# A change to a kernel

A Trainium2 kernel in Tile for eight cores. Each change is traced through the code before it is run; then its result is given, and at the end why.

## The inputs

From the reference program:

~~~python
D_MODEL = 1024
BATCH = 1
SEQ = 128
DEPTH = 2
DEC_BATCH = 1
DEC_SEQ = 512
PAST_LEN = 128
GRID_W = 64
POOL_WINDOWS = (2, 4, 8, 16)
POOL_GROUPS = 4
POOL_CH = D_MODEL // 16
POOL_WIDTH = POOL_GROUPS * POOL_CH
FNET_HEADS = 4
FNET_CH = D_MODEL // 16
FNET_WIDTH = FNET_HEADS * FNET_CH
ATTN_HEADS = 4
QK_DIM = D_MODEL // 16
V_DIM = 2 * QK_DIM
Q_WIDTH = ATTN_HEADS * 2 * QK_DIM
ATTN_WIDTH = ATTN_HEADS * V_DIM
IN_WIDTH = POOL_WIDTH + FNET_WIDTH + 2 * Q_WIDTH + ATTN_WIDTH
MIX_WIDTH = POOL_WIDTH + FNET_WIDTH + ATTN_WIDTH
IN_SPLITS = (POOL_WIDTH, POOL_WIDTH + FNET_WIDTH, POOL_WIDTH + FNET_WIDTH + Q_WIDTH, POOL_WIDTH + FNET_WIDTH + 2 * Q_WIDTH)
D_FF = 2816
N_MOD = 9
ROPE_BASE = 10000.0
ROPE_AXIS_DIM = QK_DIM // 2
Q_BLOCK = 128
ATTN_SCALE = QK_DIM ** -0.5
EPS = 1e-6
kernel_name = 'hybrid_pool_fourier_diffattn_prefix_step'
_drawn_inputs = setup_float32
def setup_float32(seed: int = 0) -> dict:
    key = jax.random.key(0)
    ks = jax.random.split(key, 25)
    def nrm(i, shape, s):
        return jax.random.normal(ks[i], shape, jnp.float32) * s
    return {
        'x_prompt': nrm(0, (BATCH, SEQ, D_MODEL), 1.0),
        'x_sample': nrm(1, (DEC_BATCH, DEC_SEQ, D_MODEL), 1.0),
        'cache_k': nrm(2, (DEC_BATCH, DEPTH, PAST_LEN, ATTN_HEADS, 2 * QK_DIM), 1.0),
        'cache_v': nrm(3, (DEC_BATCH, DEPTH, PAST_LEN, ATTN_HEADS, V_DIM), 1.0),
        'c': nrm(4, (DEC_BATCH, D_MODEL), 1.0),
        'c_ctx': nrm(5, (D_MODEL,), 1.0),
        'norm_g': 1.0 + nrm(6, (DEPTH, 3, D_MODEL), 0.1),
        'ada_w': nrm(7, (DEPTH, D_MODEL, N_MOD * D_MODEL), 0.5 * D_MODEL ** -0.5),
        'ada_b': nrm(8, (DEPTH, N_MOD * D_MODEL), 0.02),
        'ffn1_wi': nrm(9, (DEPTH, D_MODEL, 2 * D_FF), D_MODEL ** -0.5),
        'ffn1_wo': nrm(10, (DEPTH, D_FF, D_MODEL), D_FF ** -0.5),
        'ffn2_wi': nrm(11, (DEPTH, D_MODEL, 2 * D_FF), D_MODEL ** -0.5),
        'ffn2_wo': nrm(12, (DEPTH, D_FF, D_MODEL), D_FF ** -0.5),
        'w_in': nrm(13, (DEPTH, D_MODEL, IN_WIDTH), D_MODEL ** -0.5),
        'w_out': nrm(14, (DEPTH, MIX_WIDTH, D_MODEL), MIX_WIDTH ** -0.5),
        'q_norm_g': 1.0 + nrm(15, (DEPTH, QK_DIM), 0.1),
        'k_norm_g': 1.0 + nrm(16, (DEPTH, QK_DIM), 0.1),
        'lam_q1': nrm(17, (DEPTH, QK_DIM), 0.1),
        'lam_k1': nrm(18, (DEPTH, QK_DIM), 0.1),
        'lam_q2': nrm(19, (DEPTH, QK_DIM), 0.1),
        'lam_k2': nrm(20, (DEPTH, QK_DIM), 0.1),
        'attn_out_g': 1.0 + nrm(21, (DEPTH, V_DIM), 0.1),
        'pool_w': nrm(22, (DEPTH, POOL_GROUPS, POOL_CH, POOL_CH), POOL_CH ** -0.5),
        'pool_scale': 1.0 + nrm(23, (DEPTH, POOL_WIDTH), 0.1),
        'fnet_w': nrm(24, (DEPTH, FNET_HEADS, FNET_CH, FNET_CH), FNET_CH ** -0.5),
    }
def setup_float32(seed=0):
    import zlib
    import numpy as np
    out = dict(_drawn_inputs(seed))
    spreads = {}
    factors = {'q_norm_g': 5.733,
     'lam_q1': 8.0,
     'lam_k1': 7.757,
     'lam_q2': 2.868,
     'lam_k2': 8.0,
     'attn_out_g': 2.683,
     'pool_scale': 2.994}
    for name, (base, spread) in spreads.items():
        noise = np.random.default_rng([zlib.crc32(name.encode()), seed]).standard_normal(out[name].shape)
        drawn = base * np.exp(spread * noise) if base else spread * noise
        out[name] = jnp.asarray(drawn.astype(out[name].dtype))
    for name, factor in factors.items():
        out[name] = (out[name] * factor).astype(out[name].dtype)
    return out
def setup_inputs():
    return {k: jnp.asarray(v).astype(jnp.bfloat16) for k, v in setup_float32(0).items()}
~~~

## The kernel

This version passes the check below. Parts that the changes do not touch are left out, as marked.

~~~python
import math
import numpy as np
import ml_dtypes
import concourse.bass as bass
from concourse import mybir
from concourse.kernels.custom_comms.mesh import tile_mesh_allgather_device, tile_mesh_alltoall_device
BF = mybir.dt.bfloat16
F32 = mybir.dt.float32
ALU = mybir.AluOpType
ACTF = mybir.ActivationFunctionType
AX = mybir.AxisListType
GROUPS = [list(range(8))]
# ... lines 13 to 19 left out
P_, S0, S1 = 0, 1, 2
STREAMS = [(512, 128, 1, 0), (0, 256, 2, 1), (256, 256, 2, 1)]
FT = [(0, 128), (128, 128), (256, 96)]
# ... lines 23 to 39 left out
def _tables():
# ... lines 41 to 67 left out
    ac = np.zeros((8, 64, 128))
    for r in range(8):
        for L in (512, 128):
            if r < 4:
                m1, m2 = pool(L, (2, 4, 8, 16)[r]), np.zeros((L, L))
            else:
                m1, m2 = dft(L)
# ... lines 75 to 93 left out
    return dict(cos=_bf(cos), sin=_bf(sin), rotT=_bf(rot.T), big=_bf(big), small=_bf(small), ac=_bf(ac),
                mask=mask, sel=sel, blk=_bf(blk), ident=_bf(np.eye(128)))
def kernel(tc, ins, outs):
    nc = tc.nc
    V, S, P, T, SY = nc.vector, nc.scalar, nc.gpsimd, nc.tensor, nc.sync
# ... lines 99 to 102 left out
    with ExitStack() as es:
# ... lines 104 to 106 left out
        py = es.enter_context(tc.psum_pool(name="py", bufs=2))
        pm = es.enter_context(tc.psum_pool(name="pm", bufs=2))
        es.enter_context(tc.manual_schedule(engines={ET.PE, ET.Activation, ET.DVE, ET.SP, ET.Pool}))
        def wt(shape, name, dt=BF):
            return wp.tile(shape, dt, name=name)
        def at(shape, name, dt=BF, bufs=None):
            return ap.tile(shape, dt, name=name) if bufs is None else ap.tile(shape, dt, name=name, bufs=bufs)
        def zt():
            return pz.tile([128, 2, 512], F32, name="zt")
        def yt(shape=(128, 512), dt=F32):
            return py.tile(list(shape), dt, name="yt")
        def mt(shape=(128, 512), dt=F32):
            return pm.tile(list(shape), dt, name="mt")
# ... lines 120 to 122 left out
        def mm(*a, **k):
            last[0] = T.matmul(*a, **k)
        def load(out, in_, gate=None):
            d = SY.dma_start(out=out, in_=in_)
            g = last[0] if gate is None else gate
            if g is not None and gate is not False:
# ... lines 129 to 131 left out
        warm = wt([128, 1], "warm")
        V.memset(warm[:], 0.0)
        S.activation(warm[:], warm[:], ACTF.Silu)
        cond_raw = wt([128, 2], "cond_raw")
        S.dma_start(out=cond_raw[:, 0:1], in_=ins["c_ctx"][:].rearrange("(p o) -> p o", o=1))
        S.dma_start(out=cond_raw[:, 1:2], in_=ins["c"][:, :].rearrange("o p -> p o"))
        adas = [[None] * 3 for _ in range(2)]
        def load_ada(l, g, gate=None):
            a, b = ADA[g]
            adas[l][g] = wp.tile([128, (b - a) * 128], BF, name=f"ada{g}")
            load(adas[l][g][:], ins["ada_w"][l, :, a * 128:b * 128], gate)
        load_ada(0, 0, False)
        ident = wt([128, 128], "ident")
        load(ident[:], con["ident"][:, :], False)
# ... lines 146 to 154 left out
        def load_wi(l, which, j, gate=None):
            if j == 0:
                wi[l, which] = wt([128, 8, 2, FC], f"wi{which}")
            src = ins[f"ffn{which}_wi"]
            load(wi[l, which][:, :, j, :], src[l, :, bass.ds(pid * FC + j * FF, FC)].rearrange("(k p) f -> p k f", p=128),
                 gate)
        def load_wo(l, which, gate=None):
            o = wt([128, 3, D], f"wo{which}")
            so = ins[f"ffn{which}_wo"]
            load(o[:, 0:2, :], so[l, 0:256, :].rearrange("(k p) f -> p k f", p=128), gate)
            load(o[0:96, 2, :], so[l, 256:352, :], gate)
            wo[l, which] = o
# ... lines 167 to 171 left out
        S.activation(cond[:], cond_raw[:], ACTF.Silu)
        mods = [wt([128, 72, 2], f"mods{l}", F32) for l in range(2)]
        ownm = [wt([128, 9, 2], f"ownm{l}", F32) for l in range(2)]
# ... lines 175 to 178 left out
        def ada_mm(l, g):
            a, b = ADA[g]
            n = (b - a) * 2
            ps = mt((128, n))
            for i in range(b - a):
                mm(ps[:, 2 * i:2 * i + 2], adas[l][g][:, i * 128:(i + 1) * 128], cond[:], start=True, stop=True)
            part = at([128, n], f"adpart{g}", F32, bufs=1)
            r = V.tensor_copy(part[:], ps[:])
            rc = at([128, 8, n], f"adrecv{g}", F32, bufs=1)
            bcast(rc[:], part[:], "R p f -> S p R f", "ada")
            adrc[l, g] = rc
            return r
        def ada_post(l, g):
            a, b = ADA[g]
            rc = adrc[l, g]
            mv = mods[l][:, a:b, :]
            r = V.tensor_reduce(mv.rearrange("p g c -> p (g c)"), rc[:].rearrange("p r f -> p f r"), axis=AX.X, op=ALU.add)
            V.tensor_tensor(mv, mv, adab[l][:, a:b].unsqueeze(2).to_broadcast([128, b - a, 2]), op=ALU.add)
            m0, m1 = a // 8, b // 8
            V.tensor_copy(ownm[l][:, m0:m1, :].unsqueeze(2),
                          mv.rearrange("p (m k) c -> p m k c", k=8)[:, :, bass.ds(pid, 1), :])
            for s in range(3):
                if m0 <= 3 * s + 1 < m1:
# ... lines 202 to 209 stand in the diff
        hT = [wt([128, 8, HO[i] + n + 2 * t], f"hT{i}") for i, (_, n, t, _c) in enumerate(STREAMS)]
        yrecv = [wt([128, 8, n], f"yrecv{i}") for i, (_, n, t, _c) in enumerate(STREAMS)]
        msgs, sqs = [None] * 3, [None] * 3
        def norm_sq(ci):
            c0, n, t, c = STREAMS[ci]
            msgs[ci] = at([128, n + 2 * t], f"msg{ci}", bufs=1)
            sqs[ci] = at([128, n], f"sq{ci}", bufs=1)
            S.activation(sqs[ci][:], xT[:, c0:c0 + n], ACTF.Square)
        def norm_msg(l, s, ci):
            c0, n, t, c = STREAMS[ci]
            return V.tensor_scalar(msgs[ci][:, 0:n], xT[:, c0:c0 + n], gmod[l][:, s, c:c + 1], None, op0=ALU.mult)
        def norm_ss(ci):
            c0, n, t, c = STREAMS[ci]
            ps = mt((128, t))
            for i in range(t):
                mm(ps[:, i:i + 1], sqs[ci][:, i * 128:(i + 1) * 128], ones[:], start=True, stop=True)
            hl = msgs[ci][:, n:n + 2 * t].rearrange("p (t j) -> p t j", j=2)
            V.tensor_copy(hl[:, :, 0], ps[:])
            V.tensor_tensor(hl[:, :, 1], ps[:], hl[:, :, 0], op=ALU.subtract)
        def norm_send(l, s, ci):
            if ci == P_:
                V.tensor_copy(hT[P_][:, :, 0:2], mods[l][:, 24 * s:24 * s + 8, :])
            bcast(hT[ci][:, :, HO[ci]:], msgs[ci][:], "R p f -> S p R f", f"h{ci}")
        def norm_a(l, s, ci):
            norm_sq(ci)
            norm_msg(l, s, ci)
        def norm_b(l, s, ci):
            norm_ss(ci)
            norm_send(l, s, ci)
        def newton(out, x, shape):
# ... lines 240 to 242 left out
            V.tensor_scalar(out[:].bitcast(I32), sh[:], -1, 0x5F3759DF, op0=ALU.mult, op1=ALU.add)
            for _ in range(2):
                V.scalar_tensor_tensor(a[:], out[:], -0.5, out[:], op0=ALU.mult, op1=ALU.mult)
                V.tensor_tensor(a[:], a[:], x[:], op=ALU.mult)
                V.scalar_tensor_tensor(out[:], a[:], 1.5, out[:], op0=ALU.add, op1=ALU.mult)
        def rstd_a(ci, dve=False):
            _, n, t, _c = STREAMS[ci]
            ss = at([128, t], f"ss{ci}", F32)
            r = V.tensor_reduce(ss[:], hT[ci][:, :, HO[ci] + n:].rearrange("p r (t j) -> p t r j", j=2), axis=AX.XY,
                                op=ALU.add)
            V.tensor_scalar(ss[:], ss[:], 1.0 / D, EPS, op0=ALU.mult, op1=ALU.add)
            rs = at([128, t], f"rs{ci}", F32)
            if dve:
                newton(rs, ss, [128, t])
            else:
                P.tensor_tensor(rs[:], ss[:], neghalf[:, 0:t], op=ALU.pow)
            return rs, r
        def rstd_b(ci, rs, width):
            _, n, t, _c = STREAMS[ci]
            rb = at([128, t], f"rb{ci}")
            V.tensor_copy(rb[:], rs[:])
            ps = mt((128, n))
            for i in range(t):
                mm(ps[:, i * 128:(i + 1) * 128], rb[:, i:i + 1].to_broadcast([128, 128]), ident[:], start=True, stop=True)
            rT = at([128, width], f"rT{ci}", bufs=1)
            S.activation(rT[:, 0:n], ps[:], ACTF.Copy)
            return rT
        cbs = {}
        def ffn(l, s, ci, first=False):
            c0, n, t, c = STREAMS[ci]
            which = 1 if s == 0 else 2
            w = wi[l, which]
            h = hT[ci]
            pr = ci == P_
            off = HO[ci]
            if pr:
                cbs[l, s] = wt([128, 3, 2, 2], f"cb{which}", F32)
            cb = cbs[l, s]
# ... lines 281 to 354 stand in the diff
            pend[2]()
# ... lines 356 to 365 stand in the diff
                    for f in fs:
                        f0, fm = FT[f]
                        mm(banks[b][:, i * n:(i + 1) * n], wo[l, which][0:fm, f, d * 128:(d + 1) * 128], gs[f][0:fm, :],
                           start=f == 0 and i == 0, stop=f == 2 and i == nd - 1)
            for b in range(len(banks)):
                yb(b, (0, 1))
# ... lines 372 to 381 stand in the diff
        def residual(l, s, ci, y):
            c0, n, t, c = STREAMS[ci]
            dst = fin[ci][:] if l == 1 and s == 2 else xT[:, c0:c0 + n]
            V.scalar_tensor_tensor(dst, y, ownm[l][:, 3 * s + 2, c:c + 1], xT[:, c0:c0 + n], op0=ALU.mult, op1=ALU.add)
# ... lines 386 to 396 stand in the diff
            ps = mt((128, t, 128), BF)
            for i in range(t):
                T.transpose(ps[:, i, :], fin[ci][:, i * 128:(i + 1) * 128], ident[:])
            V.tensor_copy(tm[:], ps[:])
            full = ap.tile([128, t, 8, 128], BF, name=f"full{ci}", tag=f"snd{ci}", bufs=1)
            bcast(full[:], tm[:], "R p t f -> S p t R f", f"h{ci}")
            fv = full[:].rearrange("p t r f -> p t (r f)")
            if ci == P_:
                SY.dma_start(out=outs[0][0, :, :], in_=fv[:, 0, :])
            else:
                SY.dma_start(out=outs[1][0, c0:c0 + n, :].rearrange("(t p) f -> p t f", p=128), in_=fv)
        wqk, wvu, wuo, woo, kraw, vraw, polw, fnew, pscl = {}, {}, {}, {}, {}, {}, {}, {}, {}
        def load_win(l):
            a = wt([128, 8, 2, 128], "wqk_")
            b = wt([128, 8, 192], "wvu_")
            win = ins["w_in"]
            def cols(first, n, scale, sh=0):
                base = ((pid >> 1) & 3) * scale + first if sh else pid * scale + first
                return win[l, :, bass.ds(base, n)].rearrange("(k p) f -> p k f", p=128)
# ... lines 416 to 419 left out
            wqk[l], wvu[l] = a, b
        def load_small(l):
            kraw[l] = wt([128, 128], "kraw_")
            vraw[l] = wt([128, 128], "vraw_")
            load(kraw[l][:], ins["cache_k"][0, l, :, 0, :])
            load(vraw[l][:], ins["cache_v"][0, l, :, 0, :])
# ... lines 426 to 428 left out
            load(polw[l][:], ins["pool_w"][l, bass.ds(pid & 3, 1), :, :].rearrange("o c d -> (o c) d"))
            load(fnew[l][:], ins["fnet_w"][l, bass.ds(pid & 3, 1), :, :].rearrange("o c d -> (o c) d"))
            load(pscl[l][:], ins["pool_scale"][l, bass.ds((pid & 3) * 64, 64)].rearrange("(p o) -> p o", o=1))
        def load_wout(l):
# ... lines 433 to 437 left out
        cosT, sinT = wt([128, 512], "cosT"), wt([128, 512], "sinT")
        rotT, blk = wt([128, 128], "rotT"), wt([128, 2], "blk")
        big, small = wt([128, 4, 1024], "big"), wt([128, 256], "small")
        ac = wt([64, 128], "ac")
        mask, sel = wt([64, 2], "mask", F32), wt([128, 2], "sel", F32)
        lamv = wt([128, 4, 2, 64], "lamv")
        def own(name):
            c = con[name]
            if len(c.shape) == 3:
                return c[bass.ds(pid, 1), :, :].rearrange("o p f -> (o p) f")
            return c[bass.ds(pid, 1), :, :, :].rearrange("o p t f -> (o p) t f")
        def load_tabs():
            load(rotT[:], con["rotT"][:, :])
            load(blk[:], con["blk"][:, :])
            load(ac[:], own("ac"))
            load(mask[:], own("mask"))
            load(sel[:], own("sel"))
            load(small[:], own("small"))
        def load_lam():
            for j, nm in enumerate(("lam_q1", "lam_k1", "lam_q2", "lam_k2")):
                load(lamv[:, j, :, :], ins[nm][:, :].partition_broadcast(128))
        lp = wt([128, 2, 2, 64], "lp", F32)
        lame = wt([128, 2, 2], "lame", F32)
        neglam = wt([128, 2], "neglam", F32)
        def prep_lam_a():
            for j in range(2):
                V.tensor_tensor(lp[:, j, :, :], lamv[:, 2 * j, :, :], lamv[:, 2 * j + 1, :, :], op=ALU.mult)
            V.tensor_reduce(lame[:], lp[:], axis=AX.X, op=ALU.add)
        def prep_lam_b():
            S.activation(lame[:], lame[:], ACTF.Exp)
            for l in range(2):
                V.scalar_tensor_tensor(neglam[:, l:l + 1], lame[:, 1, l:l + 1], -LAM_INIT[l], lame[:, 0, l:l + 1],
                                       op0=ALU.add, op1=ALU.subtract)
        coskq = wt([128, 2, 384], "coskq")
        sinkq = wt([128, 2, 384], "sinkq")
# ... lines 473 to 494 stand in the diff
            V.tensor_scalar(wsel[:], polw[l][:], mask[:, 0:1], None, op0=ALU.mult)
# ... lines 496 to 521 stand in the diff
            c0, n, t, c = STREAMS[ci]
            mc = mixc[l]
            h = hT[ci]
            pr = ci == P_
            off = HO[ci]
            rs, _ = rstd_a(ci)
            if pr:
                mc["cb"] = wt([128, 2, 2], "cbm_", F32)
                mc["kP"] = wt([128, 128], "kP_")
                mc["vP"] = wt([128, 192], "vP_")
                mc["q"] = wt([128, 320], "q_")
            cb = mc["cb"]
            nq = 128
# ... lines 535 to 540 stand in the diff
            for k in range(8):
                mm(zk, wqk[l][:, k, 1, :], h[:, k, 0:off + n], start=k == 0, stop=k == 7)
            for k in range(8):
                mm(zq, wqk[l][:, k, 0, :], h[:, k, 0:off + n] if pr else hq[:, k, :], start=k == 0, stop=k == 7)
            w = n + nq
            rT = rstd_b(ci, rs, w)
            V.tensor_copy(rT[:, n:w], rT[:, 0:n] if pr else rT[:, bass.ds(half * 128, 128)])
            if pr:
                zv = z[:, 0:260].rearrange("p (j f) -> p j f", j=2)
                V.tensor_copy(cb[:], zv[:, :, 0:2])
            tq = at([128, w], "hn_t", F32)
            if pr:
                V.tensor_tensor(tq[:].rearrange("p (j f) -> p j f", j=2), zv[:, :, 2:130],
                                rT[:].rearrange("p (j f) -> p j f", j=2), op=ALU.mult)
            else:
                V.tensor_tensor(tq[:], z[:, 0:w], rT[:], op=ALU.mult)
            sq = at([128, w], "hn_sq")
            S.activation(sq[:, 0:n], tq[:, 0:n], ACTF.Square, bias=cb[:, 0, c:c + 1])
            S.activation(sq[:, n:w], tq[:, n:w], ACTF.Square, bias=cb[:, 1, c:c + 1])
            yield
            z2 = yt((128, t, 192))
            for i in range(t):
                for k in range(8):
                    mm(z2[:, i, :], h[:, k, off + i * 128:off + (i + 1) * 128], wvu[l][:, k, :], start=k == 0, stop=k == 7)
            nt = t + 1
            ps = mt((128, nt, 2))
            for i in range(nt):
                mm(ps[:, i, :], sq[:, i * 128:(i + 1) * 128], blk[:], start=True, stop=True)
            ms = at([128, nt, 2], "hn_ms", F32)
            V.tensor_scalar(ms[:], ps[:], 1.0 / 64, EPS, op0=ALU.mult, op1=ALU.add)
            rr = at([128, nt, 2], "hn_rr")
            P.tensor_tensor(rr[:], ms[:], neghalf[:, 0:2 * nt].rearrange("p (a b) -> p a b", b=2), op=ALU.pow)
            for i in range(t):
                dst = mc["vP"][:] if pr else mc["vv"][:, 1 + (ci - 1) * 2 + i, :]
                V.scalar_tensor_tensor(dst, z2[:, i, :], rs[:, i:i + 1], mc["cvu"][:, c, :], op0=ALU.mult, op1=ALU.add)
            yield
            px = mt((128, w))
            for i in range(nt):
                for a in range(2):
                    mm(px[a * 64:a * 64 + 64, i * 128:(i + 1) * 128], rr[:, i, a:a + 1].to_broadcast([128, 64]), ident[:],
                       start=True, stop=True)
            qn = at([128, w], "hn_qn")
            V.scalar_tensor_tensor(qn[:, 0:n], tq[:, 0:n], cb[:, 0, c:c + 1], px[:, 0:n], op0=ALU.add, op1=ALU.mult)
            V.scalar_tensor_tensor(qn[:, n:w], tq[:, n:w], cb[:, 1, c:c + 1], px[:, n:w], op0=ALU.add, op1=ALU.mult)
            if pr:
                V.tensor_scalar(mc["kP"][:], qn[:, 0:n], mc["kg"], None, op0=ALU.mult)
                V.tensor_scalar(mc["q"][:, 256:320], qn[:, bass.ds(half * 64 + 128, 64)], mc["qg"][:], None, op0=ALU.mult)
                yield
                return
            yield
            rp = mt((128, w))
            mm(rp[:, 0:n], mc["rk"][:], qn[:, 0:n], start=True, stop=True)
            mm(rp[:, n:w], mc["rq"][:], qn[:, n:w], start=True, stop=True)
            m1 = at([128, w], "hn_m1", bufs=1)
            V.tensor_tensor(m1[:], qn[:], coskq[:, ci - 1, :], op=ALU.mult)
            m2 = at([128, w], "hn_m2", bufs=1)
            V.tensor_tensor(m2[:], rp[:], sinkq[:, ci - 1, :], op=ALU.mult)
            k0 = 128 + (ci - 1) * 256
            V.tensor_tensor(mc["kT"][:, k0:k0 + 256], m1[:, 0:n], m2[:, 0:n], op=ALU.add)
            q0 = (ci - 1) * 128
            V.tensor_tensor(mc["q"][:, q0:q0 + 128], m1[:, n:w], m2[:, n:w], op=ALU.add)
            yield
        urecv = wt([64, 8, 640], "urecv")
        orecv = wt([128, 8, 320], "orecv")
        def umix(l, pr):
            mc = mixc[l]
            n = 128 if pr else 512
            ps = yt()
            for j in range(2):
                if pr:
                    mm(ps[j * 64:j * 64 + 64, 0:128], mc["vP"][:, 128:192], small[:, j * 128:(j + 1) * 128], start=True,
                       stop=True)
                else:
                    for i in range(4):
                        mm(ps[j * 64:j * 64 + 64, :], mc["vv"][:, 1 + i, 128:192], big[:, i, j * 512:(j + 1) * 512],
                           start=i == 0, stop=i == 3)
            st = at([128, n], f"ust{n}", bufs=1)
            S.activation(st[:], ps[:, 0:n], ACTF.Copy)
            yield
            ps = yt()
            mm(ps[0:64, 0:n], mc["ast"][:], st[:], start=True, stop=True)
            um = at([64, n], f"um{n}", bufs=1)
            S.activation(um[:], ps[0:64, 0:n], ACTF.Copy, scale=mc["sc"][:])
            bcast(urecv[:, :, 512:640] if pr else urecv[:, :, 0:512], um[:], "R p f -> S p R f", "mu")
            yield
        def attend(l, q0, m, pr):
            mc = mixc[l]
            kT, q = mc["kP"] if pr else mc["kT"], mc["q"]
# ... lines 629 to 632 left out
            for c in range(2):
                sc = zt()[:].rearrange("p a b -> p (a b)")
# ... lines 635 to 679 left out
            tp = mt((128, 128), BF)
            T.transpose(tp[:, 0:m], on[0:m, :], ident[0:m, 0:m])
            om = at([128, m], f"om{tag}")
            V.tensor_scalar(om[:], tp[:, 0:m], mc["og"][:], None, op0=ALU.mult)
            bcast(orecv[:, :, q0:q0 + m], om[:], "R p f -> S p R f", "mo")
            yield
        def newcache(l):
            mc = mixc[l]
            tp = mt((128, 128), BF)
            T.transpose(tp[:], mc["kP"][:], ident[:])
            kv = at([128, 128], "kv", bufs=1)
            V.tensor_scalar(kv[:], tp[:], sel[:, 0:1], None, op0=ALU.mult)
            V.scalar_tensor_tensor(kv[:], mc["vP"][:, 0:128], sel[:, 1:2], kv[:], op0=ALU.mult, op1=ALU.add)
            kr = wt([128, 8, 128], f"kvrecv{l}")
            bcast(kr[:], kv[:], "R p f -> S p R f", "kv")
            return kr
        def store_cache(l, kr):
            v = kr[:].rearrange("p (h s) f -> p h s f", s=2)
            SY.dma_start(out=outs[2][0, l, :, :, :], in_=v[:, :, 0, :])
            SY.dma_start(out=outs[3][0, l, :, :, :], in_=v[:, :, 1, :])
        def mix_out(l, ci):
            c0, n, t, c = STREAMS[ci]
            y = yt()
            for r in range(8):
                mm(y[:, 0:n], wuo[l][:, r, :], urecv[:, r, c0:c0 + n], start=r == 0, stop=False)
            yield
            q0 = {P_: 256, S0: 0, S1: 128}[ci]
            for h in range(4):
                mm(y[:, 0:n].rearrange("p (s j) -> p s j", s=2), woo[l][:, h, :], orecv[:, 2 * h:2 * h + 2, q0:q0 + n // 2],
                   start=False, stop=h == 3)
            residual(l, 1, ci, y[:, 0:n])
            yield
        def drive(gen, hooks):
            for i, _ in enumerate(gen):
                for f in hooks.get(i, ()):
                    f()
        def nx(g):
            return lambda: next(g, None)
        def L(f, *a):
            return lambda: f(*a)
        def run(g):
            for _ in g:
                pass
        def xpose(t):
            tp = mt((128, 128), BF)
            T.transpose(tp[:], xs_raw[:, t, :] if t < 4 else xp_raw[:], ident[:])
            V.tensor_copy(xT[:, t * 128:(t + 1) * 128], tp[:])
        xpose(4)
        tp = mt((128, 6), BF)
        T.transpose(tp[:], vec_raw[0:6, :], ident[0:6, 0:6])
        V.tensor_copy(vec[:, 0:6], tp[:])
        tp = mt((128, 72), BF)
        T.transpose(tp[:], adab_raw[0][:], ident[0:72, 0:72])
        V.tensor_copy(adab[0][:], tp[:])
        norm_sq(P_)
        g0 = ada_mm(0, 0)
        load_wi(0, 1, 0, g0)
        norm_ss(P_)
        for t in range(4):
            xpose(t)
        norm_sq(S0)
        norm_sq(S1)
        ada_post(0, 0)
        g1 = norm_msg(0, 0, P_)
        norm_send(0, 0, P_)
        load_wi(0, 1, 1, g1)
        norm_msg(0, 0, S0)
        norm_ss(S0)
        norm_send(0, 0, S0)
        norm_msg(0, 0, S1)
        norm_ss(S1)
        norm_send(0, 0, S1)
        def load_vecs():
            for j, nm in enumerate(("q_norm_g", "k_norm_g")):
                for hlf in range(2):
                    load(vec_raw[6 + 2 * j:8 + 2 * j, hlf * 64:hlf * 64 + 64], ins[nm][:, :])
            load(vec_raw[10:12, :], ins["attn_out_g"][:, :])
            load(adab_raw[1][:], ins["ada_b"][1, :].rearrange("(g p) -> g p", p=128))
        def prep_vec():
            tp = mt((128, 12), BF)
            T.transpose(tp[:], vec_raw[:], ident[0:12, 0:12])
            V.tensor_copy(vec[:, 6:12], tp[:, 6:12])
            tp = mt((128, 72), BF)
            T.transpose(tp[:], adab_raw[1][:], ident[0:72, 0:72])
            V.tensor_copy(adab[1][:], tp[:])
        def load_rope():
            load(cosT[:], con["cos"][:, :])
# ... lines 767 to 842 stand in the diff
            next(a0)
            next(a0)
            if l == 0:
                norm_b(1, 0, P_)
            else:
                final(P_)
            next(a1)
            next(a0)
            next(a1)
            next(a0)
            next(a0)
            next(a1)
# ... lines 855 to 903 stand in the diff
~~~

## The check

Each version is built for the chip and then run in the instruction-level simulator with its race detector on. The run must end, and the outputs must be finite and agree with the reference within bounds. A version can fail by a data race, a semaphore race, a deadlock, NaN or inf, wrong values, a read of memory that it has not written, or a refusal by the build. The simulator fills memory that was never written with NaN and refuses most reads of bytes that still belong to an earlier tile. Tile gives a tile its slot at its first write; tiles of one tag take their slots in the order in which the code first writes them, while other ready work may be reordered; a deadlock over slots is found when the kernel is built. The race detector takes semaphore waits and drains, with what follows from them, as order. Queue order serves between TensorE's matmuls and transposes, except in the row-tile case below; on another engine it does not order a compute instruction's write after an earlier compute instruction's read, whatever the distance. It also counts as data races, when nothing orders them, two engines on one PSUM bank and 32-partition quadrant, reads included; two matmuls from different row tiles of one tiling mode into one bank and quadrant; and two Pool instructions in which different Q7 cores both read or both write the same 16 partitions, the cores being counted from each operand's start partition. A wait on an engine's compute instruction covers its earlier compute instructions. Most reads of SBUF or PSUM bytes last written under another tensor's name are refused, padding included.

## Change 1, to the kernel above

~~~diff
--- before.py
+++ after.py
@@ -202,8 +202,7 @@
                     V.scalar_tensor_tensor(gmod[l][:, s, :], ownm[l][:, 3 * s + 1, :], 1.0,
                                            vec[:, 3 * l + s:3 * l + s + 1].to_broadcast([128, 2]), op0=ALU.add, op1=ALU.mult)
                 if s != 1 and m0 <= 3 * s + 2 < m1:
-                    V.tensor_scalar(ownm[l][:, 3 * s + 2, 0:1], ownm[l][:, 3 * s + 2, 0:1], 0.25, None, op0=ALU.mult)
-                    V.tensor_scalar(ownm[l][:, 3 * s + 2, 1:2], ownm[l][:, 3 * s + 2, 1:2], 0.5, None, op0=ALU.mult)
+                    V.tensor_scalar(ownm[l][:, 3 * s + 2, :], ownm[l][:, 3 * s + 2, :], 0.5, None, op0=ALU.mult)
             return r
         xT = wt([128, 640], "xT", F32)
         HO = [2, 0, 0]
@@ -281,74 +280,50 @@
             rs, _ = rstd_a(ci, first)
             rT = None
             gs, pend = [], []
-            def gate(f, fm, tt):
-                g = at([128, n], f"g{ci}_{f}", bufs=1)
-                if pr:
-                    u = at([128, n], "gu", bufs=1)
-                    V.tensor_scalar(u[0:fm], tt[0:fm, 0, :], cb[0:fm, f, 0, c:c + 1], None, op0=ALU.add)
-                    th = at([128, n], "gth")
-                    S.activation(th[0:fm], u[0:fm], ACTF.Tanh, scale=0.5)
-                    v = at([128, n], "gv")
-                    V.scalar_tensor_tensor(v[0:fm], tt[0:fm, 1, :], cb[0:fm, f, 1, c:c + 1], u[0:fm], op0=ALU.add, op1=ALU.mult)
-                    def fin_():
-                        V.scalar_tensor_tensor(g[0:fm], th[0:fm], 1.0, v[0:fm], op0=ALU.add, op1=ALU.mult)
-                else:
-                    sl = at([128, n], f"sl{ci}")
-                    S.activation(sl[0:fm], tt[0:fm, 0, :], ACTF.Silu, bias=cb[0:fm, f, 0, c:c + 1])
-                    def fin_():
-                        V.scalar_tensor_tensor(g[0:fm], tt[0:fm, 1, :], cb[0:fm, f, 1, c:c + 1], sl[0:fm], op0=ALU.add,
-                                               op1=ALU.mult)
-                gs.append(g)
-                pend.append(fin_)
             def wi_mm(z, j, f):
                 f0, fm = FT[f]
                 for k in range(8):
                     mm(z[0:fm, j, 0:off + n], w[:, k, j, f0:f0 + fm], h[:, k, 0:off + n], start=k == 0, stop=k == 7)
             def consume(f, z):
                 f0, fm = FT[f]
-                if f:
-                    pend[f - 1]()
                 if pr:
                     V.tensor_copy(cb[0:fm, f, :, :], z[0:fm, :, 0:2])
-                tt = at([128, 2, n], f"tt{ci}")
+                tt = at([128, 2, n], f"tt{ci}", bufs=3 if pr else 2)
                 V.tensor_tensor(tt[0:fm], z[0:fm, :, off:off + n], rT[0:fm, 0:n].unsqueeze(1).to_broadcast([fm, 2, n]),
                                 op=ALU.mult)
-                gate(f, fm, tt)
-            if first:
+                g = at([128, n], f"g{ci}_{f}", bufs=1)
+                sl = at([128, n], f"sl{ci}", bufs=3 if pr else 2)
+                S.activation(sl[0:fm], tt[0:fm, 0, :], ACTF.Silu, bias=cb[0:fm, f, 0, c:c + 1])
+                def gate():
+                    V.scalar_tensor_tensor(g[0:fm], tt[0:fm, 1, :], cb[0:fm, f, 1, c:c + 1], sl[0:fm], op0=ALU.add,
+                                           op1=ALU.mult)
+                gs.append(g)
+                pend.append(gate)
+            if pr:
+                zs = []
                 z = zt()
                 zs = [z[:, :, f * 130:(f + 1) * 130] for f in range(3)]
                 for j in range(2):
                     for f in range(3):
                         wi_mm(zs[f], j, f)
                     if j == 0:
-                        rT = rstd_b(ci, rs, n)
                         yield
+                rT = rstd_b(ci, rs, n)
                 for f in range(3):
                     consume(f, zs[f])
+                pend[0]()
+                pend[1]()
                 yield
-            elif pr:
-                z0 = zt()
-                for j in range(2):
-                    wi_mm(z0, j, 0)
-                yield
-                z1 = zt()
-                for j in range(2):
-                    wi_mm(z1, j, 1)
-                rT = rstd_b(ci, rs, n)
-                consume(0, z0)
-                consume(1, z1)
-                yield
-                z2 = zt()
-                for j in range(2):
-                    wi_mm(z2, j, 2)
-                consume(2, z2)
             else:
                 for f in range(3):
                     z = zt()
-                    for j in range(2):
-                        wi_mm(z, j, f)
+                    wi_mm(z, 0, f)
+                    yield
+                    wi_mm(z, 1, f)
                     if f == 0:
                         rT = rstd_b(ci, rs, n)
+                    else:
+                        pend[f - 1]()
                     consume(f, z)
                     if f < 2:
                         yield
@@ -356,10 +331,9 @@
             yield
             snd = ap.tile([128, 8, n], BF, name=f"snd{ci}", tag=f"snd{ci}", bufs=1)
             nd = 512 // n
-            banks = [yt()[:], yt()[:]]
-            if not pr:
-                z = zt()
-                banks += [z[:, 0, :], z[:, 1, :]]
+            banks = [] if pr else [yt()[:], yt()[:]]
+            zy = zt()
+            banks += [zy[:, 0, :], zy[:, 1, :]]
             def yb(b, fs):
                 for i in range(nd):
                     d = b * nd + i
@@ -372,10 +346,10 @@
             yield
             for b in range(len(banks)):
                 yb(b, (2,))
-            for b in range(2):
-                S.activation(snd[:, b * nd:(b + 1) * nd, :].rearrange("p d f -> p (d f)"), banks[b], ACTF.Copy)
             if not pr:
-                V.tensor_copy(snd[:, 4:8, :].rearrange("p d f -> p (d f)"), z[:].rearrange("p a b -> p (a b)"))
+                for b in range(2):
+                    S.activation(snd[:, b * nd:(b + 1) * nd, :].rearrange("p d f -> p (d f)"), banks[b], ACTF.Copy)
+            S.activation(snd[:, 8 - 2 * nd:8, :].rearrange("p d f -> p (d f)"), zy[:].rearrange("p a b -> p (a b)"), ACTF.Copy)
             tile_mesh_alltoall_device(tc, yrecv[ci][:], snd[:], "R p S f -> S p R f", replica_groups=GROUPS, stream=f"h{ci}")
             yield
         fin = [wt([128, n], f"fin{i}") for i, (_, n, t, _c) in enumerate(STREAMS)]
@@ -386,11 +360,12 @@
         def recv(l, s, ci):
             c0, n, t, c = STREAMS[ci]
             r = yrecv[ci]
-            V.tensor_tensor(r[:, 0:4, :], r[:, 0:4, :], r[:, 4:8, :], op=ALU.add)
+            i = V.tensor_tensor(r[:, 0:4, :], r[:, 0:4, :], r[:, 4:8, :], op=ALU.add)
             V.tensor_tensor(r[:, 0:2, :], r[:, 0:2, :], r[:, 2:4, :], op=ALU.add)
             u1 = at([128, n], f"u1_{ci}", F32, bufs=1)
             V.tensor_tensor(u1[:], r[:, 0, :], r[:, 1, :], op=ALU.add)
             residual(l, s, ci, u1[:])
+            return i
         def final(ci):
             c0, n, t, c = STREAMS[ci]
             tm = at([128, t, 128], f"tm{ci}", bufs=1)
@@ -473,22 +448,15 @@
         half = pid & 1
         def prep_sin():
             for ci in range(2):
-                V.tensor_copy(sinkq[:, ci, 0:256], sinT[:, ci * 256:ci * 256 + 256])
-                V.tensor_copy(sinkq[:, ci, 256:384], sinT[:, bass.ds(half * 128 + ci * 256, 128)])
+                S.activation(sinkq[:, ci, 0:256], sinT[:, ci * 256:ci * 256 + 256], ACTF.Copy)
+                S.activation(sinkq[:, ci, 256:384], sinT[:, bass.ds(half * 128 + ci * 256, 128)], ACTF.Copy)
         mixc = {}
         def prep_mix(l):
             kT = wt([128, 640], "kT_")
             vv = wt([128, 5, 192], "vv_")
-            tp = mt((128, 128), BF)
-            T.transpose(tp[:], kraw[l][:], ident[:])
-            V.tensor_copy(kT[:, 0:128], tp[:])
-            V.tensor_copy(vv[:, 0, 0:128], vraw[l][:])
             kg = vec[:, 8 + l:9 + l]
             qg = wt([128, 1], "qg_", F32)
             V.tensor_scalar(qg[:], vec[:, 6 + l:7 + l], SCALE, None, op0=ALU.mult)
-            rk, rq = wt([128, 128], "rk_"), wt([128, 128], "rq_")
-            V.tensor_scalar(rk[:], rotT[:], kg, None, op0=ALU.mult)
-            V.tensor_scalar(rq[:], rotT[:], qg[:], None, op0=ALU.mult)
             og = wt([128, 1], "og_", F32)
             V.tensor_scalar(og[:], vec[:, 10 + l:11 + l], 1.0 - LAM_INIT[l], None, op0=ALU.mult)
             wsel = wt([64, 64], "wsel_")
@@ -496,26 +464,36 @@
             V.scalar_tensor_tensor(wsel[:], fnew[l][:], mask[:, 1:2], wsel[:], op0=ALU.mult, op1=ALU.add)
             sc = wt([64, 1], "sc_", F32)
             V.scalar_tensor_tensor(sc[:], pscl[l][:], mask[:, 0:1], mask[:, 1:2], op0=ALU.mult, op1=ALU.add)
+            sbf = wt([128, 8, 2], "sbf_")
+            V.tensor_copy(sbf[:], mods[l][:, 24:32, :])
+            rk, rq = wt([128, 128], "rk_"), wt([128, 128], "rq_")
+            S.activation(rk[:], rotT[:], ACTF.Copy, scale=kg)
+            S.activation(rq[:], rotT[:], ACTF.Copy, scale=qg[:])
+            S.activation(vv[:, 0, 0:128], vraw[l][:], ACTF.Copy)
+            mixc[l] = dict(kT=kT, vv=vv, qg=qg, kg=kg, rk=rk, rq=rq, og=og, sc=sc, wsel=wsel, sbf=sbf)
+        def prep_mix_pe(l):
+            mc = mixc[l]
+            tp = mt((128, 128), BF)
+            T.transpose(tp[:], kraw[l][:], ident[:])
+            S.activation(mc["kT"][:, 0:128], tp[:], ACTF.Copy)
             ps = mt((128, 64))
-            mm(ps[:], ac[:], wsel[:], start=True, stop=True)
-            ast = wt([128, 64], "ast_")
-            V.tensor_copy(ast[:], ps[:])
-            mixc[l] = dict(kT=kT, vv=vv, qg=qg, kg=kg, rk=rk, rq=rq, og=og, sc=sc, ast=ast)
+            mm(ps[:], ac[:], mc["wsel"][:], start=True, stop=True)
+            mc["ast"] = wt([128, 64], "ast_")
+            S.activation(mc["ast"][:], ps[:], ACTF.Copy)
         def prep_cos(l):
             mc = mixc[l]
             for ci in range(2):
-                V.tensor_scalar(coskq[:, ci, 0:256], cosT[:, ci * 256:ci * 256 + 256], mc["kg"], None, op0=ALU.mult)
-                V.tensor_scalar(coskq[:, ci, 256:384], cosT[:, bass.ds(half * 128 + ci * 256, 128)], mc["qg"][:], None,
-                                op0=ALU.mult)
+                S.activation(coskq[:, ci, 0:256], cosT[:, ci * 256:ci * 256 + 256], ACTF.Copy, scale=mc["kg"])
+                S.activation(coskq[:, ci, 256:384], cosT[:, bass.ds(half * 128 + ci * 256, 128)], ACTF.Copy,
+                             scale=mc["qg"][:])
         def prep_cvu(l):
-            sbf = wt([128, 8, 2], "sbf_")
-            V.tensor_copy(sbf[:], mods[l][:, 24:32, :])
             cvu = wt([128, 2, 192], "cvu_", F32)
             ps = mt((128, 2, 192))
             for c in range(2):
                 for k in range(8):
-                    mm(ps[:, c, :], sbf[:, k, c:c + 1].to_broadcast([128, 128]), wvu[l][:, k, :], start=k == 0, stop=k == 7)
-            V.tensor_copy(cvu[:], ps[:])
+                    mm(ps[:, c, :], mixc[l]["sbf"][:, k, c:c + 1].to_broadcast([128, 128]), wvu[l][:, k, :], start=k == 0,
+                       stop=k == 7)
+            S.activation(cvu[:], ps[:], ACTF.Copy)
             mixc[l]["cvu"] = cvu
         qTs = {}
         def mix_in(l, ci):
@@ -535,6 +513,7 @@
             if not pr:
                 hq = ap.tile([128, 8, 128], BF, name="hq", tag=f"snd{ci}", bufs=1)
                 V.tensor_copy(hq[:], h[:, :, bass.ds(half * 128, 128)])
+            yield
             z = yt()
             zk = z[:, 0:off + n]
             zq = z[:, off + n:2 * off + n + nq]
@@ -767,76 +746,92 @@
             load(sinT[:], con["sin"][:, :])
         def load_big():
             load(big[:], own("big"))
+        def table(func):
+            S.activation(warm[:], warm[:], func)
         f0 = ffn(0, 0, P_, True)
         next(f0)
         load_wo(0, 1)
         next(f0)
         load_ada(0, 1)
         run(f0)
-        load_vecs()
-        load_tabs()
         drive(ffn(0, 0, S0), {
-            0: [L(ada_mm, 0, 1), L(load_win, 0)],
-            1: [L(ada_post, 0, 1), L(recv, 0, 0, P_), L(norm_a, 0, 1, P_), L(load_small, 0), load_rope],
-            2: [L(norm_b, 0, 1, P_), load_lam, load_big, prep_vec],
-            3: [L(load_ada, 0, 2), L(load_wout, 0)],
-            4: [L(prep_mix, 0), prep_sin, L(prep_cos, 0), L(prep_cvu, 0)],
+            0: [L(ada_mm, 0, 1), load_big],
+            1: [load_vecs, load_tabs],
+            2: [L(ada_post, 0, 1), L(load_small, 0)],
+            3: [L(recv, 0, 0, P_), L(norm_a, 0, 1, P_), L(load_win, 0)],
+            4: [prep_vec],
+            5: [L(norm_b, 0, 1, P_), L(prep_mix, 0), load_rope],
+            6: [L(prep_mix_pe, 0), L(load_ada, 0, 2), L(load_wout, 0)],
+            7: [],
         })
         for l in range(2):
             mp = mix_in(l, P_)
             up = umix(l, True)
             apn = attend(l, 256, 64, True)
             hooks = {
-                0: [L(recv, l, 0, S0), L(norm_a, l, 1, S0), nx(mp)],
-                1: [nx(mp)],
-                2: [L(norm_b, l, 1, S0), nx(mp), nx(up), nx(up)],
-                3: [nx(apn), nx(apn)],
-                4: [nx(apn)],
+                0: [nx(mp)],
+                1: [L(recv, l, 0, S0), L(norm_a, l, 1, S0)],
+                2: [nx(mp)],
+                3: [],
+                4: [L(norm_b, l, 1, S0), nx(mp)],
+                5: [nx(mp), nx(up)],
+                6: [nx(apn)],
+                7: [nx(up), nx(apn)],
             }
             if l == 0:
-                hooks[0] += [L(load_wi, 0, 2, 0)]
-                hooks[1] += [L(ada_mm, 0, 2), L(load_wi, 0, 2, 1), prep_lam_a]
-                hooks[2] += [L(load_wo, 0, 2), L(ada_post, 0, 2)]
-                hooks[3].insert(0, prep_lam_b)
-                hooks[3] += [L(load_ada, 1, 0)]
+                hooks[0] += [L(prep_cvu, 0), load_lam]
+                hooks[1] += [L(load_wi, 0, 2, 0)]
+                hooks[3] += [L(ada_mm, 0, 2), L(load_wi, 0, 2, 1), prep_sin]
+                hooks[5] += [L(ada_post, 0, 2), L(load_ada, 1, 0)]
+                hooks[6].insert(0, prep_lam_a)
+                hooks[6].insert(1, prep_lam_b)
+                hooks[7] += [L(prep_cos, 0)]
+            else:
+                hooks[6].insert(0, L(table, ACTF.Exp))
             drive(ffn(l, 0, S1), hooks)
             m0 = mix_in(l, S0)
             next(m0)
             next(apn)
             next(m0)
             next(apn)
+            next(m0)
             next(apn)
+            r = recv(l, 0, S1)
+            if l == 0:
+                load_wo(0, 2, r)
+            norm_a(l, 1, S1)
             next(m0)
+            next(apn)
+            norm_b(l, 1, S1)
             next(apn, None)
+            next(m0)
             mo = mix_out(l, P_)
             next(mo)
-            recv(l, 0, S1)
-            norm_a(l, 1, S1)
-            next(m0)
+            kr = newcache(l)
+            if l == 0:
+                ada_mm(1, 0)
+                load_wi(1, 1, 0)
             next(mo)
             norm_a(l, 2, P_)
-            norm_b(l, 1, S1)
             norm_b(l, 2, P_)
-            kr = newcache(l)
+            table(ACTF.Silu)
+            m1 = mix_in(l, S1)
+            hk = {2: [L(table, ACTF.Exp)]}
             if l == 0:
-                load_wi(1, 1, 0)
-                ada_mm(1, 0)
-            hk = {}
-            if l == 0:
-                hk[1] = [L(load_wi, 1, 1, 1)]
-                hk[2] = [L(ada_post, 1, 0)]
+                hk[0] = [L(load_wi, 1, 1, 1)]
+                hk[2] += [L(ada_post, 1, 0)]
+            hk[3] = [nx(m1)]
             drive(ffn(l, 2, P_), hk)
-            m1 = mix_in(l, S1)
             next(m1)
             if l == 0:
                 load_wo(1, 1)
+            us = umix(l, False)
             next(m1)
-            us = umix(l, False)
             next(us)
+            next(m1)
             recv(l, 2, P_)
             if l == 0:
                 norm_a(1, 0, P_)
-            next(m1)
             next(us)
             next(m1)
             a0, a1 = attend(l, 0, 128, False), attend(l, 128, 128, False)
@@ -855,49 +850,52 @@
             next(a0)
             next(a1)
             next(a0)
+            table(ACTF.Silu)
             store_cache(l, kr)
             x0, x1 = mix_out(l, S0), mix_out(l, S1)
-            hk = {0: [nx(a1)], 1: [nx(a1), nx(a1), nx(x0)]}
-            tail = [nx(x0), L(norm_a, l, 2, S0), L(norm_b, l, 2, S0), nx(x1), nx(x1), L(norm_a, l, 2, S1),
+            tail = [nx(x0), L(norm_a, l, 2, S0), nx(x1), L(norm_b, l, 2, S0), nx(x1), L(norm_a, l, 2, S1),
                     L(norm_b, l, 2, S1)]
             if l == 0:
-                drive(ffn(1, 0, P_), {0: [nx(a1)], 1: [nx(a1), nx(a1), nx(x0)], 2: tail[:2], 3: tail[2:3]})
-                tail = tail[3:]
-            else:
-                next(a1)
+                drive(ffn(1, 0, P_), {0: [nx(a1), nx(a1)], 1: [nx(a1)], 2: [nx(x0)], 3: tail[:2]})
+                tail = tail[2:]
+            else:
                 next(a1)
                 next(a1)
                 next(x0)
+                next(a1)
             for f in tail:
                 f()
             if l == 0:
                 drive(ffn(0, 2, S0), {
-                    0: [L(load_ada, 1, 1), L(load_win, 1)],
-                    1: [L(load_ada, 1, 2), L(load_small, 1)],
-                    2: [L(load_wout, 1)],
-                    3: [L(ada_mm, 1, 1)],
-                    4: [],
+                    0: [L(load_ada, 1, 1)],
+                    2: [L(load_win, 1)],
+                    4: [L(load_ada, 1, 2), L(load_small, 1)],
+                    5: [L(ada_mm, 1, 1)],
+                    6: [L(load_wout, 1)],
+                    7: [L(ada_post, 1, 1)],
                 })
                 drive(ffn(0, 2, S1), {
-                    0: [L(ada_post, 1, 1), L(recv, 0, 2, S0), L(norm_a, 1, 0, S0)],
-                    1: [L(recv, 1, 0, P_), L(norm_a, 1, 1, P_)],
-                    2: [L(norm_b, 1, 0, S0), L(norm_b, 1, 1, P_)],
-                    3: [L(ada_mm, 1, 2)],
-                    4: [],
+                    1: [L(recv, 0, 2, S0), L(norm_a, 1, 0, S0)],
+                    3: [L(recv, 1, 0, P_), L(norm_a, 1, 1, P_)],
+                    4: [L(norm_b, 1, 0, S0)],
+                    5: [L(norm_b, 1, 1, P_)],
+                    6: [L(ada_mm, 1, 2)],
                 })
                 load_wi(1, 2, 0)
                 drive(ffn(1, 0, S0), {
-                    0: [L(recv, 0, 2, S1), L(norm_a, 1, 0, S1), L(load_wi, 1, 2, 1)],
-                    1: [L(ada_post, 1, 2)],
-                    2: [L(norm_b, 1, 0, S1), L(load_wo, 1, 2)],
-                    3: [L(prep_mix, 1)],
-                    4: [L(prep_cos, 1), L(prep_cvu, 1)],
+                    0: [L(ada_post, 1, 2)],
+                    1: [L(recv, 0, 2, S1), L(norm_a, 1, 0, S1), L(load_wi, 1, 2, 1)],
+                    3: [L(load_wo, 1, 2), L(prep_mix, 1)],
+                    4: [L(norm_b, 1, 0, S1)],
+                    5: [L(prep_mix_pe, 1)],
+                    6: [L(prep_cos, 1)],
+                    7: [L(prep_cvu, 1)],
                 })
             else:
                 drive(ffn(1, 2, S0), {})
                 drive(ffn(1, 2, S1), {
-                    0: [L(recv, 1, 2, S0)],
-                    1: [L(final, S0)],
+                    1: [L(recv, 1, 2, S0)],
+                    3: [L(final, S0)],
                 })
                 recv(1, 2, S1)
                 final(S1)
~~~

### Trace

1. Hunks in order.
- `ada_post`: the branch scales 0.25 (column 0) and 0.5 (column 1) of `ownm[:, 3s+2]` become one 0.5 over both columns.
- `ffn`: the prompt's tanh gate goes and Silu serves all streams. `tt`/`sl` get bufs 3 (P) or 2 (S). P uses one `zt` with three 130-column pieces per bank; S gains a yield between the two halves of each `z`.
- `ffn` output: P's banks come from `zt`, copied by ScalarE into `snd`.
- `recv` returns its first instruction.
- `prep_sin`, `prep_mix`, `prep_cos`, `prep_cvu`: copies move to ScalarE; `prep_mix_pe` splits off; `sbf` moves into `prep_mix`.
- `mix_in`: one more yield.
- Driver: new hook tables, `table()` on `warm`, reordered loads, `newcache`, `m1`, `a1`, `x0`.

2. Scale. Did 0.25 belong to the prompt alone? `STREAMS` gives P c=0, S c=1. The old P gate was (tanh(u/2)+1)·u·v, which is 2·silu(u)·v, so 0.25 there equalled 0.5 on a plain Silu. The new `gate()` is (tt1+cb1)·silu(tt0+cb0) for all streams, and 0.5 for both columns matches it.

3. Closures. `gate` captures `g`, `tt`, `sl`, `f`, `fm`, all locals of one `consume` call, so late binding does no harm. In P, consume 0, 1, 2 come before `pend[0]()`: three `tt` and three `sl` live, bufs=3. In S, `pend[f-1]()` precedes `consume(f)`, so two slots never stall, and `pend[2]()` follows the branches for both.

4. P's PSUM. Each bank j of `z` takes pieces at columns 0:130, 130:260, 260:390, within 512. Each piece runs k=0..7 completely before the next piece's `start=k == 0`. That start clears written-bits only, per the Trainium skill's PSUM page, and no finished piece is added to later. f=2 writes 96 partitions and reads use `0:fm`. VectorE alone reads this tile.

5. Output banks. P: nd=512//128=4, banks `zy[:,0]`, `zy[:,1]`, d = b·4+i covers 0..7, and `snd[:, 8-8:8]` is 1024 elements, equal to `zy`. S: nd=2, banks yt, yt, zy0, zy1; the tail `snd[:, 4:8]` is 4·256=1024. Per bank only f=0, i=0 has start; i≥1 find clear bits and overwrite, then f=1, 2 accumulate on disjoint columns. `fm`=96 affects K only.

6. Yield counts. S: f=0 gives 0 and 1, f=1 gives 2 and 3, f=2 gives 4, then 5 after `pend[2]`, 6 after `yb(0,1)`, 7 after the send: keys 0..7 all fire. P: 0 (j=0), 1, 2 (`pend[2]`), 3, 4. `f0` gets two `next` and a `run`.

7. `mix_in` now has 5 yields for S and 4 for P. `mp`: hooks 0, 2, 4, 5 make 4. `m0`: five `next` after the drive. `m1`: hk[3], then next, next, next after `next(us)`, and one more after the second `next(us)`: 5. `apn`: hooks 6 and 7, four `next`, one with default: 7, as before. `a1`: four in the interleave, then l=0 hooks 2+1, l=1 a1, a1, x0, a1: 7 either way. `x0` is hook 2 plus `tail[0]`; `tail[2:]` holds both `x1` steps. No StopIteration.

8. Are moved reads written first? `umix(l, True)` step 1 at hook 5 needs `vP`, written by the third `mp` step at hook 4. `cvu`, read there too, comes from `prep_cvu` at hook 0 for l=0, and for l=1 in `ffn(1,0,S0)` hook 7. `ast` from `prep_mix_pe(0)` (S0 hook 6) precedes `up` step 2. `us` step 1 reads `vv` 1..4, whose S1 rows come with the third `m1` step, right before it. `neglam` is made at hook 6 ahead of `nx(apn)`, since the inserts at 0 and 1 give a, b, apn. `coskq` (hook 7) and `sinkq` (hook 3) precede the fifth `m0` step. `sbf` reads `mods` 24:32 after `ada_post(0,1)` at hook 2. `hq` under `snd{ci}` is rewritten only after that stream's alltoall.

9. Layer 1. `load_ada(1,1)` hook 0, `ada_mm(1,1)` hook 5, `ada_post(1,1)` hook 7 of `ffn(0,2,S0)`. `recv(1,0,P_)` and `norm_a(1,1,P_)` follow in S1 hook 3. `load_ada(1,2)` hook 4, `ada_mm(1,2)` S1 hook 6, `ada_post(1,2)` next. `prep_mix(1)` (hook 3) comes after `load_small(1)`; by then layer 0's readers of `vv_`, `kT_` and `coskq` have run.

10. Slots: could a held `z` starve others? In `ffn(l,0,S1)` hooks 0, 2 and 4 stand inside an open `z`, and their work takes `mt` and `yt` only (`ada_mm` at 3). `attend` enters at 6, with `zy` open. The old code ran two `attend` steps at its hook 3 with the same tile open, so this nesting holds no more. At hook 5 `umix` takes `yt` before the two bank tiles are written. In `ffn(1,0,P_)` hook 0 one `z` is open while `a1` takes steps 5 and 6; the old version also had `z0` open there for step 5. Which pool step 6 uses lies in the omitted lines; the loop's `zt` is one per c.
In l=1, `x0` holds one `yt` during `a1`'s last step, whose visible end uses `mt`.

11. `table()` applies Silu and Exp in place on `warm`: does it blow up? Values: 0, Silu 0, Exp 1, Silu 0.73; layer 1: Exp 2.08, Silu 1.85, Exp 6.3, Silu 6.3. Finite, and nobody else reads it.

12. Legality on ScalarE. `ACTF.Copy` with a pointer scale already appears in `umix` with fp32 `sc`; `qg` is fp32. `kg` is a slice of `vec`, whose dtype is in omitted lines. The dynamic offset `half * 128` now sits on ScalarE; the definition of `pid` is omitted too. ScalarE may read bf16 PSUM at element alignment (skill, PSUM page), so `tp` is fine, and `zy` spans two contiguous banks.

13. Gates. `load_wo(0, 2, r)` ties a load to `recv`'s first VectorE add, which depends on earlier issued work only; `wo2` is first read in `ffn(0,2,P_)`, after it. `load_wi(1,1,0)` reuses `wi1` after `ffn(0,0,S1)`. Per-stream order of sends on `h0`, `h1`, `h2`, `mu`, `mo` and `kv` is unchanged in kind: each receive is consumed before the next send into the same columns of that buffer.

14. Weighing. No printed line gives a fault. The riskiest new accesses are the ScalarE reads of `sinT`/`cosT` at a core-dependent offset and the one of `cosT` with `kg` as scale; the pointer-scale form is closed by `scale=mc["sc"][:]` in `umix`, while the dtype of `vec` and the engines of `pid` stay unseen. Next is slot pressure in the reordered `attend` steps. The forecast is a pass, with a build refusal or a slot deadlock as the residue.

Verdict before the run: it passes the check (chance of passing: 77 in 100).

### Result

The version passed the check.

## Why change 1 passed

A near version deadlocked:

~~~text
concourse.bass_interp.DeadlockException: Deadlock detected!
Tile yt_1674 (needed by I-1683, InstMatmult from kernel.py::124) is waiting for a slot of tag 'yt' (without tag= or offset=, a tile's tag is its name) of pool 'py' (bufs=2); all of that tag's slots are held by yt_1663, yt_1673.
If the tiles on a line above must be live at the same time, raise bufs= for their tag or give some of them another tag.
Core 0, ins I-1684, InstMatmult from kernel.py::124 deadlocked waiting for instruction I-1683, InstMatmult from kernel.py::124 to start in instruction I-1684
[cut]
~~~

From that version to this one:

~~~diff
--- before.py
+++ after.py
@@ -332,8 +332,7 @@
             snd = ap.tile([128, 8, n], BF, name=f"snd{ci}", tag=f"snd{ci}", bufs=1)
             nd = 512 // n
-            banks = [yt()[:], yt()[:]]
-            if not pr:
-                z = zt()
-                banks += [z[:, 0, :], z[:, 1, :]]
+            banks = [] if pr else [yt()[:], yt()[:]]
+            zy = zt()
+            banks += [zy[:, 0, :], zy[:, 1, :]]
             def yb(b, fs):
                 for i in range(nd):
@@ -348,8 +347,8 @@
             for b in range(len(banks)):
                 yb(b, (2,))
-            for b in range(2):
-                S.activation(snd[:, b * nd:(b + 1) * nd, :].rearrange("p d f -> p (d f)"), banks[b], ACTF.Copy)
             if not pr:
-                S.activation(snd[:, 4:8, :].rearrange("p d f -> p (d f)"), z[:].rearrange("p a b -> p (a b)"), ACTF.Copy)
+                for b in range(2):
+                    S.activation(snd[:, b * nd:(b + 1) * nd, :].rearrange("p d f -> p (d f)"), banks[b], ACTF.Copy)
+            S.activation(snd[:, 8 - 2 * nd:8, :].rearrange("p d f -> p (d f)"), zy[:].rearrange("p a b -> p (a b)"), ACTF.Copy)
             tile_mesh_alltoall_device(tc, yrecv[ci][:], snd[:], "R p S f -> S p R f", replica_groups=GROUPS, stream=f"h{ci}")
             yield
~~~

The place most easily broken is `ffn(1, 0, P_)` in layer 0. Its hook 2 runs the first step of `x0`: `mix_out` takes `y = yt()`, starts the sum and yields. That `y` is freed only after `residual`, in the second step, at hook 3. Between the two hooks `ffn` runs `yb(b, (0, 1))` on all its banks.

The tag `yt` has two slots. In this version `banks = [] if pr else [yt()[:], yt()[:]]` takes none for the prompt; its two banks come from `zy = zt()`, in another pool. One `yt` is then live there.

The near version had `banks = [yt()[:], yt()[:]]` for the prompt too: with `y`, three live tiles in two slots. Its message says that `yt_1674` waits while `yt_1663` and `yt_1673` hold the slots. The message does not name them, but its numbers, read as one running count, fit the code: after `y` (1663) come eight matmuls of `mix_out`, `snd`, the two banks (1673 and 1674) and eight matmuls of `yb` on the first bank, so I-1683 is the second bank's first matmul, and the holders are `y` and the first bank. The second bank's matmul waits for `y` to be released, yet the matmuls that finish `y` stand behind it in the fixed TensorE order.

That a slot is given at first write comes from the check's text, and that a tile waits while others hold all its tag's slots comes from the message; a tile keeps its slot until all accesses to it are done.

On a chip. No chip run of this version is shown, and a pass in the simulator leaves that open.

The trace in hindsight. Step 5 lists the banks ("`zy[:,0]`, `zy[:,1]`") and step 7 places `x0` at hook 2 and in `tail[0]`, which holds the deciding facts. Step 10 asks about slots but never counts `x0`'s `y` against the output banks of `ffn(1,0,P_)`; it checks that tile only for layer 1, so the real risk is closed by facts it did not join.

Recounted and agreeing: eight S yields, five P yields, `mp` 4, `m0` and `m1` 5, `apn` and `a1` 7. Step 10 rested on left-out `attend` lines and step 12 on the unseen dtype of `vec` and the unseen `pid`; the pass settles those doubts for the simulator. Step 13's claim about sends was asserted without a walk through each buffer.

To carry over. When generators are interleaved by hooks under a manual schedule, count at each yield the PSUM tiles of one tag that stay live across it, the paused generator's included, against `bufs`, whenever a hook moves or a tile changes pool.
